# A change to a kernel

A Trainium2 kernel in Tile. Each change is traced through the code before it is run; then its result is given, and at the end why.

## The inputs

From the reference program:

~~~python
D_MODEL = 2048
BATCH = 1
SEQ = 512
DEPTH = 1
GLA_HEADS = 4
GLA_DK = 128
GLA_DV = 256
GLA_RANK = 16
GLA_TAU = 16.0
GLA_CHUNK = 64
DIFF_HEADS = 4
DIFF_DQK = 128
DIFF_DV = 2 * DIFF_DQK
Q_BLOCK = 128
D_FF = 5632
CONV_W = 3
EPS = 1e-6
GLA_QK = GLA_HEADS * GLA_DK
GLA_V = GLA_HEADS * GLA_DV
DIFF_QK = DIFF_HEADS * 2 * DIFF_DQK
DIFF_V = DIFF_HEADS * DIFF_DV
MIX_WIDTH = GLA_V + DIFF_V
IN_SPLITS = (GLA_QK, GLA_QK, GLA_V, GLA_V, GLA_RANK, DIFF_QK, DIFF_QK, DIFF_V)
IN_COLS = sum(IN_SPLITS)
kernel_name = 'hybrid_gla_diffattn_convffn'
_drawn_inputs = setup_inputs
def setup_inputs(seed: int = 0) -> dict:
    key = jax.random.key(seed)
    ks = jax.random.split(key, 20)
    nrm = lambda k, shape: jax.random.normal(k, shape, jnp.float32)
    gain = lambda k, n: 1.0 + 0.1 * nrm(k, (DEPTH, n))
    return {
        'x': nrm(ks[0], (BATCH, SEQ, D_MODEL)),
        'attn_pre_norm': gain(ks[1], D_MODEL),
        'w_in': nrm(ks[2], (DEPTH, D_MODEL, IN_COLS)) * D_MODEL ** -0.5,
        'w_alpha_up': nrm(ks[3], (DEPTH, GLA_RANK, GLA_QK)) * GLA_RANK ** -0.5,
        'b_alpha': 0.1 * nrm(ks[4], (DEPTH, GLA_QK)),
        'gla_norm': gain(ks[5], GLA_DV),
        'lambda_q1': 0.1 * nrm(ks[6], (DEPTH, DIFF_DQK)),
        'lambda_k1': 0.1 * nrm(ks[7], (DEPTH, DIFF_DQK)),
        'lambda_q2': 0.1 * nrm(ks[8], (DEPTH, DIFF_DQK)),
        'lambda_k2': 0.1 * nrm(ks[9], (DEPTH, DIFF_DQK)),
        'diff_norm': gain(ks[10], DIFF_DV),
        'w_o': nrm(ks[11], (DEPTH, MIX_WIDTH, D_MODEL)) * MIX_WIDTH ** -0.5,
        'attn_post_norm': gain(ks[12], D_MODEL),
        'ffn_pre_norm': gain(ks[13], D_MODEL),
        'w_ffn_in': nrm(ks[14], (DEPTH, D_MODEL, 2 * D_FF)) * D_MODEL ** -0.5,
        'conv_w': nrm(ks[15], (DEPTH, CONV_W, D_FF)) * CONV_W ** -0.5,
        'conv_b': 0.02 * nrm(ks[16], (DEPTH, D_FF)),
        'w_ffn_out': nrm(ks[17], (DEPTH, D_FF, D_MODEL)) * D_FF ** -0.5,
        'ffn_post_norm': gain(ks[18], D_MODEL),
    }
def setup_inputs(seed=0):
    import zlib
    import numpy as np
    out = dict(_drawn_inputs(seed))
    spreads = {}
    factors = {'conv_b': 4.942}
    for name, (base, spread) in spreads.items():
        noise = np.random.default_rng([zlib.crc32(name.encode()), seed]).standard_normal(out[name].shape)
        drawn = base * np.exp(spread * noise) if base else spread * noise
        out[name] = __import__('jax').numpy.asarray(drawn.astype(out[name].dtype))
    for name, factor in factors.items():
        out[name] = (out[name] * factor).astype(out[name].dtype)
    return out
~~~

## The kernel

This version passes the check below. Parts that the changes do not touch are left out, as marked.

~~~python
import math
from contextlib import ExitStack
import concourse.bass as bass
import concourse.tile as tile
from concourse import mybir
from concourse.masks import make_identity
from concourse._compat import with_exitstack
F32 = mybir.dt.float32
F32R = mybir.dt.float32r
U8 = mybir.dt.uint8
AF = mybir.ActivationFunctionType
ALU = mybir.AluOpType
AX = mybir.AxisListType
PSUM = bass.MemoryType.PSUM
P = 128
D = 2048
S = 512
NT = S // P
KT = D // P
EPS = 1e-6
GH, GDK, GDV, RANK = 4, 128, 256, 16
TAU = 16.0
DH, DQK, DDV = 4, 128, 256
DFF = 5632
# ... lines 25 to 27 left out
GR = 1024
# ... lines 29 to 32 left out
def hybrid_layer(ctx: ExitStack, tc: tile.TileContext, x, attn_pre_norm, w_in, w_alpha_up, b_alpha,
# ... lines 34 to 39 left out
    w_o3 = w_o[0].rearrange("(k p) c -> p k c", p=P)
    w_f3 = w_ffn_in[0].rearrange("(k p) c -> p k c", p=P)
    w_y3 = w_ffn_out[0].rearrange("(k p) c -> p k c", p=P)
    def dma(o, i):
        return nc.sync.dma_start(out=o, in_=i)
# ... lines 45 to 49 left out
    tt = nc.vector.tensor_tensor
    ts = nc.vector.tensor_scalar
    stt = nc.vector.scalar_tensor_tensor
    mm = nc.tensor.matmul
    small = ctx.enter_context(tc.tile_pool(name="small", bufs=8))
    const = ctx.enter_context(tc.tile_pool(name="const", bufs=1))
    psm = ctx.enter_context(tc.tile_pool(name="psm", bufs=4, space=PSUM))
    psa = ctx.enter_context(tc.tile_pool(name="psa", bufs=4, space=PSUM))
    wpool = ctx.enter_context(tc.tile_pool(name="w", bufs=6))
# ... lines 59 to 64 left out
    ah = const.tile([P, NT, KT, P], F32R, name="ah")
    al = const.tile([P, NT, KT, P], F32R, name="al")
    def bank(pool=None):
        return (pool or psa).tile([P, 512], F32, name="bank", tag="bank")
    SHIFT = {0: 0, 64: 16, -64: 112}
    small_pools = []
    side = [64]
    def narrow_place():
        side[0] = -side[0]
        return side[0]
    fill = []
    pace = [0.0, 0.0]
# ... lines 77 to 86 left out
    def drain():
        while fill:
            for _ in fill.pop(0):
                pass
    def load(src, a):
        raw = wpool.tile([P, GR], F32, name="raw", tag="raw", bufs=4)
        dma(raw.rearrange("p (a b) -> p a b", a=a), src)
        return raw
    def granule(src, a, raw=None, spare=None, place=0):
        if raw is None:
            raw = load(src, a)
        if spare in small_pools:
            hi, lo = (spare.tile([P, GR], F32R, name=v, tag="split") for v in ("whi", "wlo"))
        else:
            o = SHIFT[place]
            hi, lo = ((spare or wpool).tile([P, GR + 128], F32R, name=v, tag="split")[:, o:o + GR]
                      for v in ("whi", "wlo"))
        act(hi, raw, AF.Copy)
        tt(lo, raw, hi.bitcast(F32), ALU.subtract)
        r = "p (a b) -> p a b"
        return hi.rearrange(r, a=a), lo.rearrange(r, a=a)
# ... lines 108 to 110 left out
        r = small.tile([P, width], F32, name="rs", tag="rs")
        nc.gpsimd.tensor_tensor(r, t, nhalf[:, :width], ALU.pow)
        return r
    def split(hi, lo, src):
        act(hi, src, AF.Copy)
        tt(lo, src, hi.bitcast(F32), ALU.subtract)
# ... lines 117 to 124 left out
    def bcast_row(tile_ap, row):
        dma(tile_ap, row.partition_broadcast(P))
    def mm_t(banks, g, w, t0, t1, first=0, last=KT // 4 - 1, some=range(4)):
        for i in some:
            n = i // 2
            for k in (2 * (i % 2), 2 * (i % 2) + 1):
                kk = 4 * g + k
                wh = w[0][:, k, n * P:(n + 1) * P]
                wl = w[1][:, k, n * P:(n + 1) * P]
# ... lines 134 to 138 left out
    def proj_t(w3, col, emit, order=tuple(range(KT // 4))):
        banks = [bank(psm) for _ in range(2)]
# ... lines 141 to 147 left out
    def mm_n(banks, t, g, w, first=None, last=None):
# ... lines 149 to 155 left out
    def proj_n(w3, col, emit, order=tuple(range(KT)), first=0, banks=None, seq=tuple(range(KT // 2)), upto=KT // 2):
        if banks is None:
            banks = [bank(psm) for _ in range(NT)]
        for i in range(first, upto):
            g = seq[i]
            w = granule(w3[:, order[2 * g]:order[2 * g] + 2, col:col + 512], 2)
            for t in range(NT):
                mm_n(banks, t, g, w, i == 0, i == KT // 2 - 1)
                if i == KT // 2 - 1:
                    emit(t, banks[t])
            step()
        return banks
# ... lines 168 to 170 left out
    def load_t(src, a):
        raw = room["rt"].tile([P, GR], F32, name="rt", tag="rt", bufs=room.get("bufs", 4))
        dma(raw.rearrange("p (a b) -> p a b", a=a), src)
        return raw
    class Unit:
        def __init__(self, a, block, prods, chain, out, narrow=True):
# ... lines 177 to 179 left out
        def run(self, seg, op, raws):
            c = seg[0]
            if seg[1] == "0":
                self.banks[c] = self.chain(c)
            for g in range(2):
                turn[0] += 1
                hl = granule(None, self.a, raws[g], spare=sp3 if sp3 and turn[0] % 4 == 0 else None,
                             place=narrow_place() if self.narrow else 0)
                self.prods(self.banks[c], op, g, hl, seg[1] == "0")
                step()
        def more(self, raws, j):
            for g in range(2):
                nc.gpsimd.dma_start(out=raws[g].rearrange("p (a b) -> p a b", a=self.a),
                                    in_=self.block(0, j, g), accum_op=ALU.add)
        def ahead(self):
            self.e = [room["rt"].tile([P, GR], F32, name="rt", tag="rt", bufs=4) for _ in range(2)]
            self.begin()
            for g in range(2):
                dma(self.e[g].rearrange("p (a b) -> p a b", a=self.a), self.block(1, 1, g))
            self.more(self.e, 1)
        def begin(self):
            self.t = [load_t(self.block(0, 0, g), self.a) for g in range(2)]
        def x0(self):
            if self.t is None:
                self.begin()
            self.run("x0", "a11", self.t)
            self.more(self.t, 1)
# ... lines 207 to 212 left out
        def z0(self):
            if not self.x_done:
                self.out("x0", self.banks["x"])
            self.run("z0", "s5", self.t)
            self.out("z0", self.banks["z"])
        def fetch(self):
            self.b22 = [load(self.block(1, 1, g), self.a) for g in range(2)]
        def y0(self):
            if self.b22 is None:
                self.fetch()
            for g in range(2):
                tt(self.t[g], self.t[g], self.b22[g], ALU.add)
            self.run("y0", "s2", self.t)
            self.out("y0", self.banks["y"])
        def z1(self):
            self.run("z1", "s3", self.b22)
            if not self.x_done:
                self.e = self.b22
                self.more(self.e, 1)
            self.out("z1", self.banks["z"])
        def fetch21(self):
            self.b21 = [load(self.block(1, 0, g), self.a) for g in range(2)]
        def x1(self):
            if self.b21 is None:
                self.fetch21()
            self.run("x1", "a12", self.b21)
            self.out("x1", self.banks["x"])
        def y1(self):
            self.run("y1", "s7", self.e)
            self.out("y1", self.banks["y"])
            for g in range(2):
                tt(self.t[g], self.t[g], self.b21[g], ALU.add)
        def y2(self):
            self.run("y2", "a22", self.t)
            self.out("y2", self.banks["y"])
    NOW = dict(skip_group_check=True)
    HK = KT // 2
    part = {"a11": (0, 0), "a12": (0, 1), "s7": (1, 0), "a22": (1, 1)}
    up = {}
    for n, (i, j) in part.items():
        up[n] = tuple(v[:, 2 * i:2 * i + 2, HK * j:HK * (j + 1), :] for v in (ah, al))
    def up_room(pool):
        for n in ("s5", "s2", "s3"):
            up[n] = tuple(pool.tile([P, 2, HK, P], F32R, name=f"{n}{v}", bufs=1) for v in "hl")
    def up_prods(b, op, g, w, start):
        sh, sl = up[op]
        for n in range(2):
            o = b[:, 256 * n:256 * (n + 1)].rearrange("p (t c) -> p t c", c=P)
            for k in range(4):
                wh = w[0][:, k, n * P:(n + 1) * P]
                wl = w[1][:, k, n * P:(n + 1) * P]
                kk = 4 * g + k
                mm(o, wh, sh[:, :, kk, :], start=start and kk == 0 and n == 0, stop=False, **NOW)
                mm(o, wh, sl[:, :, kk, :], start=False, stop=False, **NOW)
                mm(o, wl, sh[:, :, kk, :], start=False, stop=kk == HK - 1, **NOW)
    def token_prods(b, op, g, w, start):
        sh, sl = up[op]
        for n in range(2):
            o = b[:, 256 * n:256 * (n + 1)]
            for k in range(4):
                kk = 4 * g + k
                wh, wl = (v[:, k, :] for v in w)
                mm(o, sh[:, n, kk, :], wh, start=start and kk == 0 and n == 0, stop=False, **NOW)
                mm(o, sh[:, n, kk, :], wl, start=False, stop=False, **NOW)
                mm(o, sl[:, n, kk, :], wh, start=False, stop=kk == HK - 1, **NOW)
    def seven(ch):
        return bank(psa if ch == "y" else psm)
    def quarters(quad, copy, done):
        p1 = []
        def out(seg, v):
            if seg == "x0":
                p1.append(copy())
                act(p1[0], v, AF.Copy)
            elif seg == "z0":
                tt(quad(1, 1), v, p1[0], ALU.subtract)
            elif seg == "y0":
                stt(quad(0, 1), v, -1.0, p1[0], ALU.mult, ALU.subtract)
            elif seg == "z1":
                tt(quad(0, 1), quad(0, 1), v, ALU.add)
            elif seg == "x1":
                act(quad(0, 0), v, AF.Copy)
            elif seg == "y1":
                tt(quad(1, 1), quad(1, 1), v, ALU.subtract)
                done(1)
            elif seg == "y2":
                tt(quad(1, 0), v, p1[0], ALU.add)
                done(0)
        return lambda seg, b: out(seg, b.rearrange("p (n t) -> p n t", n=2))
    dram = ctx.enter_context(tc.tile_pool(name="dram", bufs=1, space=bass.MemoryType.DRAM))
    gqd, gkd, bd, dqd, dkd = ([dram.tile([P, 2, S], F32, name=f"{n}{i}") for i in range(m)]
                              for n, m in (("gqd", 2), ("gkd", 2), ("bd", 2), ("dqd", 4), ("dkd", 4)))
    gvd, dvd = ([dram.tile([P, NT, 256], F32, name=f"{n}{h}") for h in range(4)] for n in ("gvd", "dvd"))
# ... lines 305 to 310 stand in the diff
    start = ExitStack()
    sa = start.enter_context(tc.tile_pool(name="sa", bufs=2, side="right"))
    small_pools.append(sa)
    def big8(name):
        return sa.tile([P, 2048], F32, name=name, tag="big8", bufs=5)
    def first_half(c):
        gb = big8("gb")
        jb = sa.tile([P, GR], F32, name="jb", bufs=1)
        xts = [big8("xt") for _ in range(NT)]
        H2 = [slice(1024 * i, 1024 * (i + 1)) for i in range(2)]
        H4 = [slice(512 * i, 512 * (i + 1)) for i in range(4)]
        rs, raws, w = {}, {}, {}
        banks = [bank(psm) for _ in range(NT)]
        col = C_GV + 512 * c
        def load_x(t):
            for i in range(2):
                dma(xts[t][:, H2[i]], x2[t * P:(t + 1) * P, H2[i]])
        def load_w(*gs):
            for g in gs:
                raws[g] = load(w_in3[:, 2 * g:2 * g + 2, col:col + 512], 2)
        def weights(g):
            w[g] = granule(None, 2, raws[g], spare=sa if g == 3 else None)
        def square(t):
            ss = small.tile([P, 2], F32, name="ss2", tag="ss2", bufs=4)
# ... lines 335 to 337 left out
            nc.gpsimd.tensor_tensor(sm, ss[:, 0:1], ss[:, 1:2], ALU.add)
            rs[t] = rsqrt_mean(sm, D)
        def scale(t, *ps):
            for i in ps:
                stt(xts[t][:, H4[i]], xts[t][:, H4[i]], rs[t], gb[:, H4[i]], ALU.mult, ALU.mult)
# ... lines 343 to 345 left out
        def prods(t, *gs):
            for g in gs:
                mm_n(banks, t, g, w[g])
        load_x(0)
        bcast_row(gb[:, H2[0]], attn_pre_norm[0, H2[0]])
# ... lines 351 to 355 left out
        bcast_row(gb[:, H2[1]], attn_pre_norm[0, H2[1]])
        square(0)
        scale(0, 0, 1)
        weights(0)
        turn(0, 0, 1)
        weights(1)
        weights(2)
        square(1)
        prods(0, 0, 1)
        scale(1, 0, 1)
        prods(0, 2)
        weights(3)
        turn(1, 0, 1)
        square(2)
        prods(0, 3)
# ... lines 371 to 393 left out
        banks = first_half(0)
    sa.tile([P, 120], F32, name="pad", bufs=1)
# ... lines 396 to 398 left out
    so = early.enter_context(tc.tile_pool(name="so", bufs=1, side="right", reuse_waits="tile"))
    room["rt"] = rq = sums.enter_context(tc.tile_pool(name="rq", bufs=4, reuse_waits="tile"))
    mb = sums.enter_context(tc.tile_pool(name="mb", bufs=2, reuse_waits="tile"))
    mp = sums.enter_context(tc.tile_pool(name="mp", bufs=2, reuse_waits="tile"))
    up_room(so)
    so.tile([P, 120], F32, name="pad", bufs=1)
# ... lines 405 to 501 left out
    def s7_sums():
        for i in range(2):
            r = pair_tile("s7r").rearrange("p n (k c) -> p (n k) c", c=P)
            s7raw.append(r)
            parts = [[v[:, 2 * n + i, :HK, :].bitcast(F32) for v in (ah, al)] for n in range(2)]
# ... lines 507 to 511 left out
    def mixer_sums():
# ... lines 513 to 516 left out
        def put(n, i):
            split(up[n][0][:, i], up[n][1][:, i], q[i])
        def add(t, r, c, i, op):
            for v in (ah, al):
                tt(t, t, part_of(v, r, c, i), op)
# ... lines 522 to 537 left out
    def mix_unit(cols2, dsts, prods, store=dma):
        st = {}
        T = [slice(0, 256), slice(256, 512)]
        by_token = prods is token_prods
        def block(i, j, g):
            return w_in3[:, HK * i + 4 * g:HK * i + 4 * g + 4, cols2[j]:cols2[j] + 256]
# ... lines 544 to 553 left out
        def done(j):
# ... lines 555 to 564 left out
    pace[0] = 2.5
    proj_n(w_in3, C_GV, gv_out, first=4, banks=banks)
    drain()
# ... lines 568 to 570 left out
    pace[0], pace[1] = 0.5, 0.0
# ... lines 572 to 582 left out
    for i, u in enumerate(units):
# ... lines 584 to 589 left out
        if nxt is None:
            early.close()
            ga = mixer.enter_context(tc.tile_pool(name="ga", bufs=2, side="right", reuse_waits="tile"))
            u.fetch21()
            gla_in[0] = gla_load(0)
        if i == 0:
            drain()
# ... lines 597 to 614 left out
    drain()
    sums.close()
    mc = mixer.enter_context(tc.tile_pool(name="mc", bufs=2, reuse_waits="tile"))
    now, agenda = [0], {}
    def spawn(gen, at):
        agenda.setdefault(max(math.ceil(at), now[0]), []).append(gen)
    def tick():
        for gen in agenda.pop(now[0], []):
            wait = next(gen, None)
            if wait is not None:
                agenda.setdefault(now[0] + wait, []).append(gen)
        now[0] += 1
    def tg(name):
        return mc.tile([P, S], F32, name=name, tag="tg", bufs=4)
# ... lines 629 to 658 left out
        stt(qe.rearrange(V, n=nb), dv[:, :, hs:], SG, q.rearrange(V, n=nb)[:, :, hs:], ALU.mult, ALU.mult)
# ... lines 660 to 668 left out
    def gla_tail(h):
# ... lines 670 to 693 left out
        st, last = None, None
        for c in range(5):
# ... lines 696 to 721 left out
            last = go, rsqrt_mean(ss, GDV)
            yield STATE_EVERY - 1
    def query_block(h, qb):
# ... lines 725 to 765 left out
        tt(r2, ls[1], lam, ALU.mult)
        p, p1 = ps[0][0], ps[1][0]
        ts(p1[:, :nk], p1[:, :nk], r2, None, ALU.mult)
        stt(p[:, :nk], p[:, :nk], ls[0], p1[:, :nk], ALU.mult, ALU.subtract)
        yield 2
        tb = bank()
# ... lines 772 to 775 left out
        act(aT[:, :nk], tb[:, :nk], AF.Copy)
        yield 2
        po = bank()
        for j in range(qb + 1):
            mm(po[:, :DDV], aT[:, j * P:(j + 1) * P], vs[h][:, j, :], start=j == 0, stop=j == qb)
        yield 1
        on = mc.tile([P, DDV], F32, name="on", tag="on", bufs=2)
        tt(on, po[:, :DDV], dnb, ALU.mult)
# ... lines 784 to 787 left out
        act(on, on, AF.Copy, scale=r)
        yield 2
        ob = bank()
# ... lines 791 to 793 left out
        o = mc.tile([P, 2, P], F32, name="do", tag="do", bufs=2)
        act(o, ob[:, :2 * P].rearrange("p (j c) -> p j c", j=2), AF.Copy)
        dma(dod[h][:, :, qb * P:(qb + 1) * P], o)
        if qb == NT - 1:
            heads_done[1] = h + 1
    def gated_row(c, t):
        sg = ga.tile([P, S], F32, name="sg", tag="sg", bufs=3)
        dma(sg, sgd[c][:, t, :])
        o = mc.tile([P, S], F32, name="ro", tag="ro", bufs=2)
        dma(o, god[c][:, t, :])
        yield 3
        tt(o, o, sg, ALU.mult)
        yield 2
        b = bank()
        for j in range(4):
            nc.tensor.transpose(b[:, j * P:(j + 1) * P], o[:, j * P:(j + 1) * P], ident)
        bv = b.rearrange("p (k c) -> p k c", k=4)
        k = slice(8 + 4 * c, 12 + 4 * c)
        yield 1
        act(ah[:, t, k, :], bv, AF.Copy)
        yield 1
        tt(al[:, t, k, :], bv, ah[:, t, k, :].bitcast(F32), ALU.subtract)
    def reload(h):
        assert heads_done[1] > h
        rows = [row("dr", dod[h][:, n, :]).rearrange("p (t c) -> p t c", c=P) for n in range(2)]
        yield 3
        for n in range(2):
            act(ah[:, :, 2 * h + n, :], rows[n], AF.Copy)
# ... lines 822 to 827 stand in the diff
        dma(t, o)
        yield 1
    def gate(c, t, b):
        sg = mc.tile([P, S], F32, name="sg", tag="ro", bufs=2) if (c, t) == (0, 3) else (
            ga.tile([P, S], F32, name="sg", tag="gr", bufs=6) if c else ga.tile([P, S], F32, name="sg", tag="sg", bufs=3))
        act(sg, b, AF.Sigmoid)
        yield 1
        tt(sg, sg, b, ALU.mult)
        dma(sgd[c][:, t, :], sg)
    heads_done = [0, 0]
    gran = []
    def plan_t(col, dst, order):
        banks = []
        def run(i, q, w):
            if not banks:
                banks.extend(bank(psm) for _ in range(2))
            mm_t(banks, order[i], w, 0, NT, order[0], order[-1], (q,))
            if i == 3 and q % 2:
                spawn(held_rows(dst[:, q // 2, :], banks[q // 2]), now[0] + 1)
        for i, g in enumerate(order):
            gran.append((w_in3[:, 4 * g:4 * g + 4, col:col + 256], 4, lambda q, w, i=i: run(i, q, w)))
    def plan_n(w3, col, seq, order=tuple(range(KT)), done=None):
        banks = []
        def run(i, q, w):
            if not banks:
                banks.extend(bank(psm) for _ in range(NT))
            mm_n(banks, q, seq[i], w, i == 0, i == KT // 2 - 1)
            if i == KT // 2 - 1:
                spawn(done(q, banks[q]), now[0] + (2 if q == 0 else 1))
        for i, g in enumerate(seq):
            gran.append((w3[:, order[2 * g]:order[2 * g] + 2, col:col + 512], 2, lambda q, w, i=i: run(i, q, w)))
        return banks
    LATE = (4, 5, 6, 7, 0, 1, 2, 3)
    FIRST = (0, 1, 4, 5, 2, 6, 7, 3)
    order = [(s + 8) % 16 for s in range(KT)]
    for h in range(STRASSEN_HEADS, DH):
        plan_t(C_DQ + 256 * h, dqd[h], (2, 3, 0, 1) if h == STRASSEN_HEADS else (0, 1, 2, 3))
        plan_t(C_DK + 256 * h, dkd[h], (0, 1, 2, 3))
# ... lines 866 to 873 stand in the diff
    spawn(rows_of(1), 8)
    for h in range(GH):
        t0 = 1 + 8 * h * GLA_EVERY
        spawn(gla_head(h), t0)
        for li in range(len(LEVELS)):
            spawn(gla_level(h, li), t0 + (li + 1) * GLA_EVERY)
        spawn(gla_tail(h), t0 + 7 * GLA_EVERY + 1)
    for i in range(DH * NT):
        spawn(query_block(i // NT, i % NT), 3 + i * BLOCK_EVERY)
# ... lines 883 to 888 stand in the diff
    def high(i):
        src, a, _ = gran[i]
        raw = load(src, a)
        hi, lo = (wpool.tile([P, GR + 128], F32R, name=n, tag="split")[:, :GR] for n in ("whi", "wlo"))
        act(hi, raw, AF.Copy)
        splits[i] = [x.rearrange("p (a b) -> p a b", a=a) for x in (hi, lo)] + [hi, lo, raw]
    def low(i):
        _, _, hi, lo, raw = splits[i]
        tt(lo, raw, hi.bitcast(F32), ALU.subtract)
# ... lines 898 to 906 stand in the diff
        while agenda:
            tick()
        spawn(reload(DH - 1), now[0])
        while agenda:
            tick()
    mixer.close()
    x1d = [dram.tile([P, D], F32, name=f"x1d{t}") for t in range(NT)]
    wo, rw, ws = ExitStack(), ExitStack(), ExitStack()
    wp = wo.enter_context(tc.tile_pool(name="wo", bufs=1, reuse_waits="tile"))
    m = wp.tile([P, 4, NT * S], F32, name="m")
    ssm = wp.tile([P, NT, 32], F32, name="ssm")[:, :, :5]
    g1 = {}
    def gain_row(c):
        g1[c] = wp.tile([P, S], F32, name="g1", tag="g1", bufs=2)
        bcast_row(g1[c], attn_post_norm[0, 512 * c:512 * (c + 1)])
    gain_row(0)
    gain_row(1)
    rwp = rw.enter_context(tc.tile_pool(name="rw", bufs=2, side="right", reuse_waits="tile"))
    room.update(rt=rwp, bufs=2)
    def m_row(t):
        return m[:, :, S * t:S * (t + 1)]
    def by_column(v):
        return v.rearrange("p (c x) -> p c x", c=4)
    def evac_m(c, t, b):
# ... lines 931 to 966 stand in the diff
            return w_o3[:, k0:k0 + 4, 512 * c + 256 * j:512 * c + 256 * (j + 1)]
        mt = m[:, c, :].rearrange("p (t e) -> p t e", t=NT)
        p1 = rwp.tile([P, 2, 256], F32, name="p1", bufs=1)
        jk = rwp.tile([P, 2, 256], F32, name="jk7", bufs=1)
        rwp.tile([P, 120], F32, name="pad", bufs=1)
        def quad(h, j):
            return mt[:, 2 * h:2 * h + 2, 256 * j:256 * (j + 1)]
        def gain(h, j, v):
            g = g1[c][:, None, 256 * j:256 * (j + 1)].to_broadcast([P, 2, 256])
            for n in range(2):
                act(jk[:, n, :], v[:, n, :], AF.Square, accum_out=ssm[:, 2 * h + n, c + j:c + j + 1])
            tt(quad(h, j), v, g, ALU.mult)
        def out(seg, b):
# ... lines 980 to 985 stand in the diff
                stt(quad(0, 1), v, -1.0, p1, ALU.mult, ALU.subtract)
# ... lines 987 to 1044 stand in the diff
            nc.vector.reduce_sum(ss, ssm[:, t, :], axis=AX.X)
            rs[t] = rsqrt_mean(ss, D)
        def residual(t):
            stt(m_row(t), m_row(t), rs[t], by_column(xr[t]), ALU.mult, ALU.add)
            dma(by_column(x1d[t]), m_row(t))
        def square(t):
            ss = small.tile([P, 1], F32, name="ss", tag="ss")
            act(by_column(xr[t]), m_row(t), AF.Square, accum_out=ss)
            rs[t] = rsqrt_mean(ss, D)
# ... lines 1054 to 1070 stand in the diff
        scale(0)
        prods(1, 1, 2, 3, 4, 5, 6, 7)
        evac(1)
        turn(0, 0, 1)
        residual(1)
        turn(0, 2, 3)
        square(1)
        scale(1)
        prods(2, 1, 2, 3, 4, 5, 6, 7)
        evac(2)
        turn(1, 0, 1)
        residual(2)
        turn(1, 2, 3)
        square(2)
        prods(3, 1, 2, 3, 4, 5, 6, 7)
        weights_f(wa, 0, 0)
        weights_f(wa, 0, 1)
        scale(2)
        evac(3)
        weights_f(wa, 0, 2)
# ... lines 1091 to 1108 stand in the diff
            mm_t(ba, g, wa[g], 2, 4)
        bb2 = [bank() for _ in range(2)]
        for g in range(3):
            mm_t(bb2, g, wb[g], 2, 4)
        weights_f(wb, DFF, 3)
        mm_t(bb, 3, wb[3], 0, 2)
# ... lines 1115 to 1120 stand in the diff
    rp = ctx.enter_context(tc.tile_pool(name="rp", bufs=4, reuse_waits="tile"))
    fp = ctx.enter_context(tc.tile_pool(name="fa", bufs=2, reuse_waits="tile"))
    sums = ExitStack()
    so = sums.enter_context(tc.tile_pool(name="so", bufs=1, reuse_waits="tile"))
    ud0 = dram.tile([P, 4, S], F32, name="ud0")
    SN = ("a11", "a12", "a22", "s5", "s2", "s7", "s3")
    sd = [{n: dram.tile([P, 2, S], F32, name=f"sd{c}{n}") for n in SN} for c in range(NG // 2)]
    def pair_tile():
        return fp.tile([P, 2, S], F32, name="u", tag="u", bufs=6)
    def flat_tile():
        return pair_tile().rearrange("p n t -> p (n t)")
    def conv(c, b, f):
        act(c, b, AF.Identity, bias=conv_col(3, f), scale=conv_col(2, f))
        stt(c[:, 1:], b[:, :S - 1], conv_col(1, f), c[:, 1:], ALU.mult, ALU.add)
        stt(c[:, 2:], b[:, :S - 2], conv_col(0, f), c[:, 2:], ALU.mult, ALU.add)
        act(c, c, AF.Gelu_apprx_tanh)
    def first_pair(pr):
        c = pair_tile()
        def emit_a(n, b):
            conv(c[:, n, :], b, 2 * pr + n)
        def emit_b(n, b, b2=None):
            s = c[:, n, :]
            if b2 is None:
                tt(s, s, b, ALU.mult)
            else:
                tt(s[:, :2 * P], s[:, :2 * P], b[:, :2 * P], ALU.mult)
                tt(s[:, 2 * P:], s[:, 2 * P:], b2[:, 2 * P:], ALU.mult)
# ... lines 1148 to 1152 left out
        else:
            proj_t(w_f3, 256 * pr, emit_a)
            proj_t(w_f3, DFF + 256 * pr, emit_b)
        dma(ud0[:, 2 * pr:2 * pr + 2, :], c)
    room.update(rt=rp, bufs=4)
# ... lines 1158 to 1160 left out
    def up_sums():
        for i in range(2):
            def blk(r, c):
                return [v[:, 2 * r + i, HK * c:HK * (c + 1), :].bitcast(F32) for v in (ah, al)]
            a11, a12, a21, a22 = blk(0, 0), blk(0, 1), blk(1, 0), blk(1, 1)
# ... lines 1166 to 1168 left out
            tt(q, a21[0], a22[0], ALU.subtract)
            tt(q, q, a21[1], ALU.add)
            tt(q, q, a22[1], ALU.subtract)
            split(up["s5"][0][:, i], up["s5"][1][:, i], q)
            yield
            tt(q, q, a11[0], ALU.subtract)
            tt(q, q, a11[1], ALU.subtract)
            split(up["s2"][0][:, i], up["s2"][1][:, i], q)
            yield
            tt(q, q, a12[0], ALU.add)
            tt(q, q, a12[1], ALU.add)
            split(up["s3"][0][:, i], up["s3"][1][:, i], q)
# ... lines 1181 to 1189 left out
    pace[0] = 1.0
    first_pair(1)
    drain()
    def up_unit(gi, br):
        col0 = DFF * br + 512 * gi
        T = [slice(0, 256), slice(256, 512)]
        st = {}
        def block(i, j, g):
            return w_f3[:, HK * i + 4 * g:HK * i + 4 * g + 4, col0 + 256 * j:col0 + 256 * (j + 1)]
# ... lines 1199 to 1204 left out
        def done(j):
# ... lines 1206 to 1219 left out
    def token_sums(gi, u0, u1):
        c, i = (gi - 1) // 2, (gi - 1) % 2
        T = [slice(0, 256), slice(256, 512)]
        a11, a21, a12, a22 = u0[:, :, T[0]], u0[:, :, T[1]], u1[:, :, T[0]], u1[:, :, T[1]]
        def put(n, src):
            dma(sd[c][n][:, i, :].rearrange("p (n t) -> p n t", n=2), src)
        def add(n, x, y, op):
            t = fp.tile([P, 2, 256], F32, name=n, tag="p1" if gi == NG - 1 and n in ("s7", "s3") else "sum", bufs=2)
            tt(t, x, y, op)
            put(n, t)
            return t
# ... lines 1231 to 1233 left out
        s5 = add("s5", a21, a22, ALU.subtract)
        s2 = add("s2", s5, a11, ALU.subtract)
# ... lines 1236 to 1241 left out
    def stage(c, n):
        raw = staged[c, n] = ff.tile([P, GR], F32, name="st", tag="st", bufs=4)
# ... lines 1244 to 1248 left out
    def down_prods(b, op, g, w, start):
        sh, sl = (piece(v, *place[op]) for v in (ah, al))
# ... lines 1251 to 1262 left out
    def down_unit(c, cb):
        def block(i, j, g):
            gi = 2 * c + 1 + g
            col = 1024 * cb + 512 * j
            return w_y3[:, 4 * gi + 2 * i:4 * gi + 2 * i + 2, col:col + 512]
        def chain(ch):
            return [bank(psm if ch == "x" else psa) for _ in range(2)]
        def out(seg, b):
            for j in range(2):
# ... lines 1272 to 1274 left out
                half, col, sign = {"z0": (1, 1, 1), "y0": (0, 1, -1), "z1": (0, 1, 1), "x1": (0, 0, 1),
                                   "y1": (1, 1, -1), "y2": (1, 0, 1)}[seg]
                into(quarter(acc[2 * half + j], 2 * cb + col), b[j], sign, c == 0 and seg in ("z0", "y0", "x1", "y2"))
        return Unit(2, block, down_prods, chain, out, narrow=False)
    ups = [up_unit(gi, br) for gi in range(1, NG) for br in range(2)]
    for i, u in enumerate(ups):
# ... lines 1281 to 1286 left out
        if nxt is None:
            sums.close()
            ff = ctx.enter_context(tc.tile_pool(name="ff", bufs=2, reuse_waits="tile"))
# ... lines 1290 to 1326 left out
    for i, u in enumerate(downs):
# ... lines 1328 to 1332 left out
        first = i % 2 == 0
# ... lines 1334 to 1357 left out
    def ffn_out_weights(gi, c):
        return [granule(w_y3[:, 4 * gi + 2 * q:4 * gi + 2 * q + 2, 512 * c:512 * (c + 1)], 2,
                        spare=sp3 if (c, q) == (3, 1) else None) for q in range(2)]
    def ffn_out_part(us, gr, t, c):
        b = bank()
        for k in range(4):
            uh, ul = us[k]
            hi, lo = gr[k // 2]
# ... lines 1366 to 1371 left out
    def gain(t, c, eng):
        a = quarter(acc[t], c)
        jk = fp.tile([P, S], F32, name="jk6", tag="p1", bufs=2)
        act(jk, a, AF.Square, accum_out=ssf[t][:, c:c + 1])
        eng.tensor_tensor(a, a, quarter(g3, c), ALU.mult)
    def last_group(gi, us):
# ... lines 1378 to 1387 left out
        rs = {}
        x1 = {t: v[:, h].rearrange("p k c -> p (k c)").bitcast(F32)
# ... lines 1390 to 1392 left out
        def finish(t, *ps):
            for i in ps:
                sl = slice(512 * i, 512 * (i + 1))
# ... lines 1396 to 1399 left out
                elif i % 2:
                    sl = slice(512 * i - 512, 512 * (i + 1))
# ... lines 1402 to 1418 left out
    for q, at in enumerate(((3, 1), (0, 0))):
        raw = ff.tile([P, GR], F32, name="st", tag="st", bufs=4)
        dma(raw, ud0[:, 2 * q:2 * q + 2, :].rearrange("p n t -> p (n t)"))
        hi, lo = (piece(v, *at) for v in (ah, al))
# ... lines 1423 to 1430 left out
def kernel(**inputs):
# ... lines 1432 to 1438 left out
    for name in _INS:
        a = _np.ascontiguousarray(inputs[name])
        arrays[f"in_{name}_dram"] = a
        args.append(nc.dram_tensor(f"in_{name}_dram", a.shape, _mybir.dt.from_np(a.dtype), kind="ExternalInput").ap())
    for i, (shape, dtype) in enumerate(_OUTS):
        dt = _mybir.dt.from_np(_np.dtype(dtype))
        args.append(nc.dram_tensor(f"out_{i}_dram", shape, dt, kind="ExternalOutput").ap())
# ... lines 1446 to 1450 left out
~~~

## The check

Each version is built for the chip and then run in the instruction-level simulator with its race detector on. The run must end, and the outputs must be finite and agree with the reference within bounds. A version can fail by a data race, a semaphore race, a deadlock, NaN or inf, wrong values, a read of memory that it has not written, or a refusal by the build. The simulator fills memory that was never written with NaN and refuses most reads of bytes that still belong to an earlier tile. Tile gives a tile its slot at its first write; tiles of one tag take their slots in the order in which the code first writes them, while other ready work may be reordered; a deadlock over slots is found when the kernel is built.

## Change 1, to the kernel above

~~~diff
--- before.py
+++ after.py
@@ -305,6 +305,7 @@
     dod = [dram.tile([P, 2, S], F32, name=f"dod{h}") for h in range(DH)]
     god = [dram.tile([P, NT, 512], F32, name=f"god{c}") for c in range(2)]
     sgd = [dram.tile([P, NT, 512], F32, name=f"sgd{c}") for c in range(2)]
+    esd = {n: [dram.tile([P, S], F32, name=f"{n}e{i}") for i in range(2)] for n in ("s5", "s7")}
     a21d = [dram.tile([P, 2, HK, P], F32, name=f"a21{v}") for v in "hl"]
     mixer = ExitStack()
     mx1 = mixer.enter_context(tc.tile_pool(name="mx1", bufs=1))
@@ -822,6 +823,17 @@
         yield 1
         for n in range(2):
             tt(al[:, :, 2 * h + n, :], rows[n], ah[:, :, 2 * h + n, :].bitcast(F32), ALU.subtract)
+    def early_sums(n, i):
+        t = tg(n)
+        tv = t.rearrange("p (k x) -> p k x", x=P)
+        (a, b), (y, z) = ([v[:, 2 * h + i, HK * c:HK * c + 4, :].bitcast(F32) for v in (ah, al)]
+                          for h, c in {"s5": ((1, 0), (1, 1)), "s7": ((0, 0), (1, 0))}[n])
+        tt(tv, a, y, ALU.subtract)
+        yield 1
+        tt(tv, tv, b, ALU.add)
+        yield 1
+        tt(tv, tv, z, ALU.subtract)
+        dma(esd[n][i], t)
     def held_rows(t, b):
         o = ga.tile([P, S], F32, name="qs", tag="sg", bufs=3)
         act(o, b, AF.Copy)
@@ -866,8 +878,7 @@
     plan_n(w_in3, C_GG, LATE, done=lambda t, b: gate(0, t, b))
     plan_n(w_in3, C_GG + 512, tuple(range(8)), done=lambda t, b: gate(1, t, b))
     END = 4 * len(gran)
-    banks = plan_n(w_o3, 0, FIRST, order)
-    gran.pop()
+    banks = plan_n(w_o3, 0, FIRST, order, lambda t, b: unit_0(t, b))
     def rows_of(h):
         gla_in[h] = gla_load(h)
         yield 1
@@ -883,6 +894,9 @@
     for t in range(NT):
         spawn(gated_row(0, t), END - 10 + 3 * t)
         spawn(gated_row(1, t), END + 3 + 3 * t)
+    for k, n in enumerate(("s5", "s7")):
+        for i in range(2):
+            spawn(early_sums(n, i), END + 13 + 6 * k + 3 * i)
     for h, at in enumerate((END - 16, END - 10, END + 4)):
         spawn(reload(h), at)
     splits = {}
@@ -898,9 +912,9 @@
     with tc.manual_schedule(engines=IN_ORDER):
         high(0)
         low(0)
-        for i, (_, _, run) in enumerate(gran):
+        for i, (_, _, run) in enumerate(gran[:-1]):
             for q in range(4):
-                if i + 1 < len(gran) and q < 2:
+                if q < 2:
                     (high, low)[q](i + 1)
                 run(q, splits[i])
                 tick()
@@ -931,36 +945,39 @@
         i = c + (c > 2)
         tt(m[:, c, S * t:S * (t + 1)], b, g1[c], ALU.mult)
         act(b, b, AF.Square, accum_out=ssm[:, t, i:i + 1])
+    jobs = []
     def o_sums():
-        q, r = ([m[:, c, GR * i:GR * (i + 1)].rearrange("p (k x) -> p k x", x=P) for i in range(2)] for c in (2, 3))
-        def blk(h, c, i):
-            return [v[:, 2 * h + i, HK * c:HK * (c + 1), :].bitcast(F32) for v in (ah, al)]
-        def put(n, i):
-            split(up[n][0][:, i], up[n][1][:, i], q[i])
-        def add(n, i, parts, op):
-            for p in parts:
-                tt(q[i], q[i], p, op)
-            put(n, i)
-        for i in range(2):
-            (x0, x1), (y0, y1) = blk(1, 0, i), blk(1, 1, i)
-            tt(q[i], x0, y0, ALU.subtract)
-            tt(q[i], q[i], x1, ALU.add)
-            tt(q[i], q[i], y1, ALU.subtract)
-            put("s5", i)
-            yield
-        for i in range(2):
-            add("s2", i, blk(0, 0, i), ALU.subtract)
-            yield
-        for i in range(2):
-            add("s3", i, blk(0, 1, i), ALU.add)
-            yield
-        for i in range(2):
-            (x0, x1), (y0, y1) = blk(0, 0, i), blk(1, 0, i)
-            tt(r[i], x0, y0, ALU.subtract)
-            tt(r[i], r[i], x1, ALU.add)
-            tt(r[i], r[i], y1, ALU.subtract)
-            s7o.append(r[i])
-            yield
+        q, r = ([m[:, c, GR * i:GR * (i + 1)].rearrange("p (k x) -> p k x", x=P) for i in range(2)] for c in (3, 2))
+        def blk(h, c, i, k=slice(0, HK)):
+            return [v[:, 2 * h + i, HK * c:HK * (c + 1), :][:, k].bitcast(F32) for v in (ah, al)]
+        def put(n, i, v):
+            def run():
+                split(up[n][0][:, i], up[n][1][:, i], v)
+            jobs.append(run)
+        def rest(t, x, y):
+            def run():
+                tt(t, x[0], y[0], ALU.subtract)
+                tt(t, t, x[1], ALU.add)
+                tt(t, t, y[1], ALU.subtract)
+            jobs.append(run)
+        def add(t, x, op):
+            jobs.append(lambda: tt(t, t, x, op))
+        K = slice(4, HK)
+        for n, v, x, y in (("s5", q, (1, 0), (1, 1)), ("s7", r, (0, 0), (1, 0))):
+            for i in range(2):
+                dma(v[i][:, :4], esd[n][i].rearrange("p (k x) -> p k x", x=P))
+                rest(v[i][:, K], blk(*x, i, K), blk(*y, i, K))
+            if n == "s5":
+                for i in range(2):
+                    put(n, i, v[i])
+        for n, c, op in (("s2", 0, ALU.subtract), ("s3", 1, ALU.add)):
+            for i in range(2):
+                for x in blk(0, c, i):
+                    add(q[i], x, op)
+                put(n, i, q[i])
+            if n == "s2":
+                for i in range(2):
+                    put("s7", i, r[i])
     def o_unit(c):
         def block(i, j, g):
             k0 = HK * (1 - i) + 4 * g
@@ -980,6 +997,8 @@
             v = b.rearrange("p (n t) -> p n t", n=2)
             if seg == "x0":
                 act(p1, v, AF.Copy)
+            elif seg == "x1":
+                gain(0, 0, v)
             elif seg == "z0":
                 tt(quad(1, 1), v, p1, ALU.subtract)
             elif seg == "y0":
@@ -987,58 +1006,132 @@
             elif seg == "z1":
                 tt(quad(0, 1), quad(0, 1), v, ALU.add)
                 gain(0, 1, quad(0, 1))
-            elif seg == "x1":
-                gain(0, 0, v)
             elif seg == "y1":
                 tt(quad(1, 1), quad(1, 1), v, ALU.subtract)
                 gain(1, 1, quad(1, 1))
             elif seg == "y2":
                 tt(quad(1, 0), v, p1, ALU.add)
                 gain(1, 0, quad(1, 0))
-        return Unit(4, block, token_prods, seven, out)
-    s7o = []
-    proj_n(w_o3, 0, lambda t, b: evac_m(0, t, b), order, first=7, banks=banks, seq=FIRST)
+        return block, out
+    def unit_0(t, b):
+        evac_m(0, t, b)
+        yield 1
+    def unit_1(t, b):
+        evac_m(1, t, b)
+        yield 1
+    def plain(i, ahead):
+        for q in range(4):
+            if q < 2:
+                ahead(q)
+            gran[i][2](q, splits[i])
+            tick()
+            if q != 1:
+                spare_job()
+    def o_plain():
+        first = len(gran) - 1
+        plan_n(w_o3, 512, tuple(range(8)), order, done=unit_1)
+        last = len(gran) - 1
+        o_sums()
+        for i in range(first, last):
+            plain(i, lambda q: (high, low)[q](i + 1) if i + 1 < last else seven_prep(0, q))
+            if i == first + 1:
+                gain_row(2)
+        seven_half(0, lambda q: seven_prep(1, q), spare_job)
+        seven_half(1, lambda q: (high, low)[q](last), spare_job)
+        ow["more"](ow["t"], 0, 1)
+        ow["b21"]()
+        ow["b22"]()
+        plain(last, lambda q: seven_prep(2, q))
+        gain_row(3)
+    def rt_pair():
+        return [rwp.tile([P, GR], F32, name="rt", tag="rt", bufs=2) for _ in range(2)]
+    ow = {}
+    def seven_plan(c):
+        block, out = o_unit(c)
+        ow.update(out=out, t=rt_pair(), w={}, bank={})
+        def fetch(v, i, j):
+            for g in range(2):
+                dma(v[g].rearrange("p (a b) -> p a b", a=4), block(i, j, g))
+        def raws():
+            return [wpool.tile([P, GR], F32, name="raw", tag="raw", bufs=4) for _ in range(2)]
+        def more(v, i, j):
+            for g in range(2):
+                nc.gpsimd.dma_start(out=v[g].rearrange("p (a b) -> p a b", a=4), in_=block(i, j, g), accum_op=ALU.add)
+        def b21():
+            ow["b21"] = raws()
+            fetch(ow["b21"], 1, 0)
+        def b22():
+            ow["b22"] = raws()
+            fetch(ow["b22"], 1, 1)
+        ow.update(b21=b21, b22=b22, more=more)
+        fetch(ow["t"], 0, 0)
+    SEGS = (("x0", "a11", "t"), ("z0", "s5", "t"), ("y0", "s2", "t"), ("z1", "s3", "b22"), ("x1", "a12", "b21"),
+            ("y1", "s7", "b22"), ("y2", "a22", "t"))
+    def seven_prep(i, part):
+        src = ow[SEGS[i // 2][2]][i % 2]
+        if part == 0:
+            o = SHIFT[narrow_place()]
+            hi, lo = (wpool.tile([P, GR + 128], F32R, name=n, tag="split")[:, o:o + GR] for n in ("whi", "wlo"))
+            act(hi, src, AF.Copy)
+            ow["w"][i] = hi, lo
+        else:
+            hi, lo = ow["w"][i]
+            tt(lo, src, hi.bitcast(F32), ALU.subtract)
+            ow["w"][i] = [v.rearrange("p (a b) -> p a b", a=4) for v in (hi, lo)]
+    def seven_half(i, ahead, *do):
+        seg, op, _ = SEGS[i // 2]
+        if seg[1] == "0":
+            ow["bank"][seg[0]] = bank(psm if seg[0] == "z" else psa)
+        b, g, w = ow["bank"][seg[0]], i % 2, ow["w"][i]
+        sh, sl = up[op]
+        for n in range(2):
+            if n == 0:
+                for f in do:
+                    f()
+            if ahead is not None:
+                ahead(n)
+            o = b[:, 256 * n:256 * (n + 1)]
+            for k in range(4):
+                kk = 4 * g + k
+                wh, wl = (v[:, k, :] for v in w)
+                mm(o, sh[:, n, kk, :], wh, start=seg[1] == "0" and kk == 0 and n == 0, stop=False, **NOW)
+                mm(o, sh[:, n, kk, :], wl, start=False, stop=False, **NOW)
+                mm(o, sl[:, n, kk, :], wh, start=False, stop=kk == HK - 1, **NOW)
+            tick()
+    def seven_out(seg):
+        ow["out"](seg, ow["bank"][seg[0]])
+    def add_to_t(g, v):
+        tt(ow["t"][g], ow["t"][g], v[g], ALU.add)
+    def spare_job():
+        if jobs:
+            jobs.pop(0)()
+    pools = {}
+    def room_for_last():
+        ws.close()
+        pools["sp2"] = wo.enter_context(tc.tile_pool(name="sp2", bufs=8, reuse_waits="tile"))
+        small_pools.append(pools["sp2"])
+        pools["xr"] = wo.enter_context(tc.tile_pool(name="wx", bufs=2, reuse_waits="tile"))
+    def room_for_norm():
+        rw.close()
+        wg = wo.enter_context(tc.tile_pool(name="wg", bufs=1, side="right", reuse_waits="tile"))
+        pools["g2"] = wg.tile([P, D], F32, name="g2")
+        wg.tile([P, 120], F32, name="pad")
+        bcast_row(pools["g2"], ffn_pre_norm[0])
     up_room(ws.enter_context(tc.tile_pool(name="ws", bufs=1, reuse_waits="tile")))
     for v, d in zip((ah, al), a21d):
         dma(d, v[:, 2:4, :HK, :].bitcast(F32))
-    fill.append(o_sums())
-    pace[0], pace[1] = 1.0, 0.0
-    ou = o_unit(2)
-    proj_n(w_o3, 512, lambda t, b: evac_m(1, t, b), order)
-    drain()
-    gain_row(2)
-    ou.x0()
-    for i, r in enumerate(s7o):
-        split(up["s7"][0][:, i], up["s7"][1][:, i], r)
-    ou.z0()
-    ou.y0()
-    ou.z1()
-    ws.close()
-    sp2 = wo.enter_context(tc.tile_pool(name="sp2", bufs=8, reuse_waits="tile"))
-    small_pools.append(sp2)
-    wx = wo.enter_context(tc.tile_pool(name="wx", bufs=2, reuse_waits="tile"))
-    gain_row(3)
-    ou.x1()
-    ou.y1()
-    for v, d in zip((ah, al), a21d):
-        nc.gpsimd.dma_start(out=v[:, 2:4, :HK, :].bitcast(F32), in_=d)
-    ou.y2()
-    rw.close()
-    wg = wo.enter_context(tc.tile_pool(name="wg", bufs=1, side="right", reuse_waits="tile"))
-    g2 = wg.tile([P, D], F32, name="g2")
-    wg.tile([P, 120], F32, name="pad")
-    bcast_row(g2, ffn_pre_norm[0])
+    seven_plan(2)
     def to_ffn():
-        banks = [bank(psm) for _ in range(NT)]
+        banks = []
         w, wa, wb, xr, rs = {}, {}, {}, {}, {}
         def weights(g):
             s = 2 * LATE[g]
-            w[g] = granule(w_o3[:, order[s]:order[s] + 2, 1536:2048], 2, spare=sp2 if g > 3 else None)
+            w[g] = granule(w_o3[:, order[s]:order[s] + 2, 1536:2048], 2, spare=pools["sp2"] if 0 < g < 5 else None)
         def prods(t, *gs):
             for g in gs:
                 mm_n(banks, t, LATE[g], w[g], g == 0, g == KT // 2 - 1)
         def evac(t):
-            xr[t] = wx.tile([P, D], F32, name="xr", tag="xr", bufs=2)
+            xr[t] = pools["xr"].tile([P, D], F32, name="xr", tag="xr", bufs=2)
             dma(xr[t], x2[t * P:(t + 1) * P, :])
             evac_m(3, t, banks[t])
             ss = small.tile([P, 1], F32, name="ss", tag="ss")
@@ -1054,17 +1147,55 @@
         def scale(t):
             for i in range(4):
                 sl = slice(512 * i, 512 * (i + 1))
-                stt(xr[t][:, sl], m[:, i, S * t:S * (t + 1)], rs[t], g2[:, sl], ALU.mult, ALU.mult)
+                stt(xr[t][:, sl], m[:, i, S * t:S * (t + 1)], rs[t], pools["g2"][:, sl], ALU.mult, ALU.mult)
         def turn(t, *ps):
             for i in ps:
                 transpose_into_act(xr[t][:, 512 * i:512 * (i + 1)], t, 4 * i, 4)
         def weights_f(d, c0, g, spare=None):
             d[g] = granule(w_f3[:, 4 * g:4 * g + 4, c0:c0 + 256], 4, spare=spare, place=narrow_place())
-        for g in range(KT // 2):
-            weights(g)
-        for t in range(NT):
-            prods(t, 0)
-        prods(0, 1, 2, 3, 4, 5, 6, 7)
+        t = ow["t"]
+        b21, b22 = ow["b21"], ow["b22"]
+        def half(i, *do):
+            seven_half(i, lambda q: seven_prep(i + 1, q), *do)
+        seven_out("x0")
+        while jobs:
+            spare_job()
+        half(2, lambda: add_to_t(0, b22))
+        half(3, lambda: add_to_t(1, b22))
+        half(4, lambda: seven_out("z0"))
+        half(5, lambda: add_to_t(0, b21))
+        half(6, lambda: seven_out("y0"))
+        ow["more"](b22, 0, 1)
+        half(7, lambda: add_to_t(1, b21))
+        room_for_last()
+        half(8, lambda: seven_out("z1"))
+        half(9)
+        half(10, lambda: seven_out("x1"))
+        seven_half(11, lambda q: q or weights(0))
+        for v, d in zip((ah, al), a21d):
+            nc.gpsimd.dma_start(out=v[:, 2:4, :HK, :].bitcast(F32), in_=d)
+        banks.extend(bank(psm) for _ in range(NT))
+        prods(0, 0)
+        seven_out("y1")
+        prods(1, 0)
+        seven_prep(12, 0)
+        seven_prep(12, 1)
+        prods(2, 0)
+        weights(1)
+        prods(3, 0)
+        half(12)
+        weights(2)
+        seven_half(13, None)
+        weights(3)
+        weights(4)
+        seven_out("y2")
+        weights(5)
+        prods(0, 1, 2, 3)
+        weights(6)
+        prods(0, 4, 5)
+        weights(7)
+        prods(0, 6, 7)
+        room_for_norm()
         evac(0)
         residual(0)
         square(0)
@@ -1091,18 +1222,18 @@
         ba = [bank(psm) for _ in range(2)]
         bb = [bank(psm) for _ in range(2)]
         mm_t(ba, 0, wa[0], 0, 2)
-        weights_f(wa, 0, 3, sp2)
+        weights_f(wa, 0, 3, pools["sp2"])
         residual(3)
         turn(2, 0, 1, 2, 3)
         square(3)
         mm_t(ba, 1, wa[1], 0, 2)
         mm_t(ba, 2, wa[2], 0, 2)
         scale(3)
-        weights_f(wb, DFF, 0, sp2)
+        weights_f(wb, DFF, 0, pools["sp2"])
         mm_t(ba, 3, wa[3], 0, 2)
         turn(3, 0, 1, 2, 3)
-        weights_f(wb, DFF, 1, sp2)
-        weights_f(wb, DFF, 2, sp2)
+        weights_f(wb, DFF, 1, pools["sp2"])
+        weights_f(wb, DFF, 2, pools["sp2"])
         for g in range(3):
             mm_t(bb, g, wb[g], 0, 2)
         for g in range(4):
@@ -1115,6 +1246,7 @@
         mm_t(bb2, 3, wb[3], 2, 4)
         return ba, list(zip(bb, bb2))
     with tc.manual_schedule(engines=IN_ORDER):
+        o_plain()
         ba, bb = to_ffn()
     wo.close()
     NG = NF // 4
~~~

### Trace

Step 1. The diff, in order.
- `esd`: four DRAM tiles [P, 512] for the first halves of s5 and s7.
- `early_sums`: one `tg` slot of `mc`, reads `ah`/`al`, three Vector ops, one DMA to `esd`.
- `plan_n(w_o3, 0, ...)` gets a `done` and no longer pops its last granule. The loop runs over `gran[:-1]` but still splits that granule.
- `early_sums` is spawned at END+13, +16, +19 and +22.
- `o_sums` becomes a list `jobs`. Scratch q moves to `m` column 3 and r to column 2.
- `o_unit` returns `block, out`.
- `unit_0`, `unit_1`, `plain` and `o_plain` are new: column block 1 by ticks, with jobs between.
- `seven_plan/prep/half/out`, `add_to_t` and the room functions replace `ou`. They use `wpool` tags `raw` (4) and `split` (6), `rt` (2), psm and psa.
- `to_ffn` now contains the seven-product unit from segment z0 on, the restore from `a21d`, and the loads of the last w_o block.

Step 2. Are the `ah` bytes ready for `early_sums`? s5 reads tokens 2+i, k 0:4 and 8:12. Heads 0 and 1 fill k 0:4 through `reload` at END-16 and END-10, finished near END-6. `gated_row(0, t)` fills k 8:12: it starts by END-1 and needs 3+2+1+1 ticks, so END+6. The sums start at END+13. s7 reads k 0:4 only. The views are [P, 4, 128] and match `tv`. Ready.

Step 3. Are the halves complete? `dma(v[i][:, :4], esd[n][i]...)` fills k 0:4 of the scratch, and `rest` over `K = slice(4, HK)` fills 4:8 with x0-y0+x1-y1, the formula of the removed code. All 1024 columns have a writer before `put`.

Step 4. Banks at the join. In the last granule of block 0, q=0 falls at tick N and spawns `unit_0` for N+2; q=3 spawns for N+4. Block 1 first writes its bank 0 at N+4, after the evacuation issued at N+2, and its bank 3 at N+7, after the one at N+4. No PSUM cycle arises. The same holds for the z bank after block 1.

Step 5. Which memory does operand s7 use? `part` has `"s7": (1, 0)`, so `up["s7"]` is `v[:, 2:4, 0:8, :]` of `ah` and `al`: tokens 2 and 3, k 0:8. That is the live a21 quadrant. It is saved by `dma(d, v[:, 2:4, :HK, :]...)` and restored only after half 11. Every plain product over those bytes ahead of the restore must therefore precede `put("s7", i, ...)`. The removed code split s7 after `ou.x0()`, with all of block 1 already issued.

Step 6. Job numbers, counted from 1.
- s5: rest, rest, put, put = 1 to 4.
- s7: rest, rest = 5 and 6.
- s2: (add, add, put) twice = 7 to 12.
- `if n == "s2"`: put s7 0 = 13, put s7 1 = 14.
- s3: 15 to 20.

The s5 and s7 `rest` jobs that read a21 come before 13. Inside the list the order is sound.

Step 7. When do the jobs run against the granules? `plain` calls `spare_job()` for q = 0, 2, 3, so three jobs a granule. `first` is the last granule of block 0 and `last` is 8 further on.
- first (block 0, g=3): jobs 1 to 3.
- block 1, g=0: 4 to 6.
- g=1: 7 to 9.
- g=2: 10 to 12.
- g=3: q=0 runs token tile 0, then job 13; q=1; q=2 runs token tile 2, then job 14; q=3 runs token tile 3, then job 15.

Does g=3 read k 6 and 7? The body of `mm_n` is left out, but each granule loads two k rows, `order[2 * g]:order[2 * g] + 2`. With `order = (s + 8) % 16`, g=3 loads w_o rows 14 and 15, the rows of diff head 3, and `reload` puts that head at `2 * h + n` = 6, 7. `FIRST` also ends in 3 so that this granule can follow `reload(DH - 1)`. So g=3 reads `ah[:, t, 6:8, :]`.

Job 13 has by then run `split(up["s7"][0][:, 0], ...)`, writing `ah[:, 2, 0:8]` and `al[:, 2, 0:8]`. Job 14 does the same to token tile 3 just before q=3. The products at q=2 and q=3 take s7 = a11-a21 where a21 is needed.

Step 8. Could ordering save the old value? These are tracked tiles under a manual order. The split is issued before the matmul and overlaps it, so the matmul waits for it as a read after write. It is no race: the new value is always read. The restore comes far later. The values are finite.

Step 9. Size of the error. In block 1, output columns 512:1024 of tokens 256 to 511 carry 2 of 16 k tiles computed from a11-a21. The surplus is of the order of the mixer activations times w_o. It enters `m`, the sum of squares for the norm, the residual and the whole FFN.

Step 10. The unit's operands. `more(t, 0, 1)` follows preps 0 and 1. b22 is added to t[0] in half 2 and t[1] in half 3, before preps 4 and 5. b21 is added in halves 5 and 7, after those preps. `more(b22, 0, 1)` follows prep 7 and precedes prep 10. The recurrence matches the Unit's.

Step 11. Slots. The raw of `last` plus four for b21 and b22 make five on four slots; `low(last)` is issued before them and frees one. For splits, w[0], 12 and 13 fill six. w[1] to w[4] use the eight `sp2` slots, and w[5] to w[7] use the six `wpool` slots once w[0], 12 and 13 are consumed. No cycle.

Step 12. Scratch reuse. r lies in `m` column 2, which the unit first writes in `seven_out("z0")`, after `while jobs`. q in column 3 is overwritten only by `evac_m(3, ...)`. `ws.close()` follows half 7, the last reader of s3.

Step 13. One fault is found, certain on every schedule: jobs 13 and 14 overwrite a21 in the middle of block 1's granule g=3. The build and synchronisation appear to go through, so the forecast is finite outputs outside the bounds.

Verdict before the run: it gives wrong values (chance of passing: 5 in 100).

### Result

The version read memory that it had not written, or went out of bounds.

~~~text
RuntimeError: Attempt to read data for psum tensor bank_7314 (id: 224) accessed memory that's potentially conflicting with
  - bank_6815 (line 68, id: 217)
~~~

## Trying a fix

The message says that a read through `bank_7314` (id 224) met PSUM bytes held by the earlier `bank_6815` (id 217); line 68, the line of `bank`, belongs to the latter. The added `seven_half` opens a bank whenever `seg[1] == "0"`, so for halves 0 and 1 alike. In half 1, `kk` runs from 4, so no product has `start`, and the fresh bank is accumulated onto an old tile's bytes; the first half's sums are lost. Halves 3 and 5 do the same. Likely `bank_7314` is half 1's. `Unit.run` opens one bank per opening segment, so the repair must do so too, not add a start. Step 7's separate fault also needs mending: jobs 13 and 14 overwrite a21 during granule 3. Queued after s3, the s7 splits become jobs 19 and 20, in granule 5.

~~~diff
--- before.py
+++ after.py
@@ -976,7 +976,6 @@
                     add(q[i], x, op)
                 put(n, i, q[i])
-            if n == "s2":
-                for i in range(2):
-                    put("s7", i, r[i])
+        for i in range(2):
+            put("s7", i, r[i])
     def o_unit(c):
         def block(i, j, g):
@@ -1081,5 +1080,5 @@
     def seven_half(i, ahead, *do):
         seg, op, _ = SEGS[i // 2]
-        if seg[1] == "0":
+        if seg[1] == "0" and i % 2 == 0:
             ow["bank"][seg[0]] = bank(psm if seg[0] == "z" else psa)
         b, g, w = ow["bank"][seg[0]], i % 2, ow["w"][i]
~~~

Each first segment now starts one bank in its even half and adds to it in its odd half, with three fewer banks in all. Eight granules of three jobs hold all 20, and `while jobs` still precedes `seven_out("z0")` and half 10, so scratch r and operand s7 stay valid. The risk is a later fault that the early stop hid, such as `gain_row(3)` coming before the last `unit_1`, though the build accepted that slot order. Chance of passing: 82 in 100.

The patched version passed the check.

The run confirms the two hunks together, without a chip run; neither was tested alone, so that the late s7 splits are needed rests on the code, and in part on the body of `mm_n`, which is left out: that granule 3 reads k 6 and 7 is inferred from the rows it loads. The patch cures the fault: one bank and one start per opening segment, for x, z and y alike. It adds no wait, and all of the change stays; the s7 splits merely come last among the jobs. That the named tile is half 1's remains likely. `gain_row(3)` before the last `unit_1` did no harm.

## Why change 1 failed

The rule that decides the case is in the Trainium skill's PSUM page: a matmul without `first_mm` adds to what PSUM holds where the written bit is set and overwrites where it is clear. A bank newly taken for a sum therefore needs a start on its first matmul or, on trn2, a zero fill and no start at all. Before the change, `Unit.run` called `self.chain(c)` once, ahead of `for g in range(2)`.

A chip would be harmed too: `seven_out` would read only the second half's bank, without the products of the first.

The second fault has its own rule: a read after a write waits for the write but gets the new value. An operand that borrows live `ah` and `al` bytes may be written only after the last read ahead of the restore that wants the old ones, be it a product, a sum or the DMA that saves them.

The trace in hindsight. No step ran `seven_half`. Step 10 checked only the weight operands and closed with "The recurrence matches the Unit's". Step 4 dealt with the hand-over of banks between blocks and took one bank per opening segment for granted. Running i=0 and i=1 by hand would have shown two `bank(...)` calls for x0, the second without a `start`.

Steps 5 to 9 recount correctly. By the code that second fault would give wrong values, but no run tested it on its own. The patched version queues the s7 splits as jobs 19 and 20, at q=0 and q=2 of g=5, after the last product of block 1 that reads k 6 and 7.

Step 13 wrongly took this for the one fault and expected finite outputs, while the run stopped at a refused PSUM read.

To carry over. When a loop over the halves of one accumulation group is turned into separate calls, run the first two calls by hand: the PSUM bank must be taken once, and its first matmul must have `start`, unless the bank was zeroed and, on trn2, no matmul on it has one.
